# A change to a kernel

A Trainium2 kernel in raw Bass. Each change is traced through the code before it is run; then its result is given, and at the end why.

## The inputs

From the reference program:

~~~python
D_MODEL = 1024
BATCH = 1
SEQ = 256
DEPTH = 2
CHUNK = 64
Q_BLOCK = 128
HEAD_DIM = 64
SB_HEADS = 4
MLA_HEADS = 8
MLA_Q_RANK = 256
MLA_KV_RANK = 128
MLA_NOPE = 64
MLA_ROPE = 32
MLA_V = 64
ROPE_THETA = 10000.0
CK_HEADS = 4
CK_LEFT_CHUNKS = 8
REL_CLIP = 128
D_SB = SB_HEADS * HEAD_DIM
D_MLA = MLA_HEADS * MLA_V
D_CK = CK_HEADS * HEAD_DIM
D_MIX = D_SB + D_MLA + D_CK
IN_SIZES = (D_SB, D_SB, D_SB, MLA_Q_RANK, MLA_KV_RANK, MLA_ROPE, D_CK, D_CK, D_CK)
IN_COLS = sum(IN_SIZES)
IN_SPLITS = tuple(int(v) for v in np.cumsum(IN_SIZES)[:-1])
GROUP_SPLITS = (D_SB, D_SB + D_MLA)
D_FF = 2816
N_EXPERTS = 8
TOP_K = 2
N_DENSE = (DEPTH + 1) // 2
N_MOE = DEPTH // 2
EPS = 1e-6
NEG = -1e30
DEPTH_2 = 1
SSD_EXPAND = 2
D_INNER = SSD_EXPAND * D_MODEL
SSD_HEAD_DIM = 64
SSD_HEADS = D_INNER // SSD_HEAD_DIM
SSD_GROUPS = 8
D_STATE = 128
SSD_CONV = 4
SSD_CHUNK = 128
SSD_CONV_DIM = D_INNER + 2 * SSD_GROUPS * D_STATE
SSD_NORM_GROUP = D_INNER // SSD_GROUPS
ATTN_BLOCK = 128
def setup_inputs(seed=0):
    out = dict(first_inputs(seed))
    for name, value in second_inputs(seed + 1).items():
        if name != "x":
            out[name + "_2"] = value
    return out
def setup_inputs(seed=0):
    import zlib
    import numpy as np
    out = dict(_drawn_inputs(seed))
    spreads = {}
    factors = {'mla_q_norm': 2.801,
     'mla_q_qknorm': 3.122,
     'ck_q_qknorm': 3.772,
     'ck_k_qknorm': 3.929,
     'ssd_conv_b_2': 4.431,
     'q_norm_g_2': 8.0,
     'k_norm_g_2': 8.0,
     'ffn_conv_b_2': 4.606}
    for name, (base, spread) in spreads.items():
        noise = np.random.default_rng([zlib.crc32(name.encode()), seed]).standard_normal(out[name].shape)
        drawn = base * np.exp(spread * noise) if base else spread * noise
        out[name] = __import__('jax').numpy.asarray(drawn.astype(out[name].dtype))
    for name, factor in factors.items():
        out[name] = (out[name] * factor).astype(out[name].dtype)
    return out
~~~

## The kernel

This version passes the check below. Parts that the changes do not touch are left out, as marked.

~~~python
from contextlib import ExitStack, contextmanager
import numpy as np
import concourse.bass as bass
from concourse import mybir
F32 = mybir.dt.float32
FR = mybir.dt.float32r
I32 = mybir.dt.int32
ALU = mybir.AluOpType
ACT = mybir.ActivationFunctionType
AX = mybir.AxisListType
T, D, FF, NE = 256, 1024, 2816, 8
KT = D // 128
# ... lines 13 to 48 left out
def plan():
    p = ada(0, 0, 2048)
    for l in range(2):
        p += panels(f"in{l}", "w_in", (l,), KT, 0, IN1)
        mod = ada(0, 2048, 6144) if l == 0 else []
        p += mod[:GAPS[l][0]]
        p += panels(f"qup{l}", "w_q_up", (l,), 2, 0, 768)
        p += panels(f"kvup{l}", "w_kv_up", (l,), 1, 0, 1024)
        p += mod[GAPS[l][0]:]
        p += panels(f"out{l}", "w_out", (l,), KT, 0, D)
        if l == 0:
            ffn = gate_up("ffn", "ffn_w_gate", "ffn_w_up", (0,)) + down("ffnd", "ffn_w_down", (0,))
            mod = [("acc", "ada_w", (1,), [(k, c, 1024), (k + 1, c, 1024)]) for c in range(0, 6144, 1024)
                   for k in range(0, KT, 2)]
            for n, slot in enumerate(ffn):
                p += [slot] + (mod[n - 3:n - 2] if n > 2 else [])
# ... lines 65 to 135 left out
    def wait(self, *tokens):
        for tok in tokens:
            if tok is None:
                continue
            if isinstance(tok, list):
                self.wait(*tok)
                continue
            sem, v = tok
            if v > 0 and self.seen.get(id(sem), 0) < v:
                self.seen[id(sem)] = v
                self.prog.append(lambda e, sem=sem, v=v: e.wait_ge(sem, v))
# ... lines 147 to 156 left out
class Builder:
# ... lines 158 to 161 left out
        self.PE = Engine(sem("s_pe"), False)
        self.V = Engine(sem("s_dve"), True)
# ... lines 164 to 237 left out
    def accumulate(self, blocks, slot, loaded):
        g = blocks[0][1] // 1024
        acc = self.xn[:, g % 2, :]
# ... lines 241 to 246 left out
        if k == KT - 1:
# ... lines 248 to 253 left out
            def keep():
                self.free[7] = self.tt(self.mod[:, 1, 8 * g:8 * g + 8], self.ps[7][:, 0:8], self.col("ab1", 8 * g, 8),
# ... lines 256 to 312 left out
    def act(self, out, a, fn, *w, scale=1.0, bias=0.0, accum=None, **k):
        if fn == ACT.Copy:
            return self.A(lambda e: e.activation(out, a, fn, scale=scale), *w, **k)
        if accum is None:
            return self.A(lambda e: e.activation(out, a, fn, scale=scale, bias=bias), *w, **k)
        return self.A(lambda e: e.activation(out, a, fn, scale=scale, bias=bias, accum_out=accum), *w, **k)
# ... lines 319 to 376 left out
    def mod_part(self, layer, c0, c1, acc, turned):
        def turn(c, u, tok):
# ... lines 379 to 384 left out
            self.free[turned] = self.tt(self.mod[:, layer, j:j + 2], self.ps[turned][:, 0:2],
# ... lines 386 to 433 left out
    def norm_rows(self, x, xn, *w):
        for i in range(2):
            a = self.act(xn[:, i, :], x[:, i, :], ACT.Square, *w, accum=self.ssq[:, i:i + 1])
        r = self.rstd(self.rs[:, 0:2], self.ssq[:, 0:2], 2, D, a)
        one = self.ts(xn[:, 0, :], x[:, 0, :], self.rs[:, 0:1], None, ALU.mult)
        return [one, self.act(xn[:, 1, :], x[:, 1, :], ACT.Identity, r, scale=self.rs[:, 1:2])]
# ... lines 440 to 478 left out
        i, h0, n, S = job["i"], job["h0"], job["n"], job["S"]
# ... lines 480 to 487 left out
        i, h0, n, S = job["i"], job["h0"], job["n"], job["S"]
# ... lines 489 to 494 left out
        i, h0, n, S = job["i"], job["h0"], job["n"], job["S"]
# ... lines 496 to 529 left out
    def softmax_middle(self, bias, scale, nmax, den, rden):
        def middle(i, h0, n, S, ps, p, last, pair):
            for j in range(2):
                a = self.stt(p[:, j:n:2, :], ps[j][:, 0:n // 2 * S].rearrange("p (h s) -> p h s", h=n // 2), scale,
# ... lines 534 to 542 left out
    def sb_middle(self):
        def middle(i, h0, n, S, ps, z, last, pair):
            m01 = self.cst("sb01")[:, 256 - S:256].unsqueeze(1).to_broadcast([128, n, S])
            mneg = self.cst("sbneg")[:, 256 - S:256].unsqueeze(1).to_broadcast([128, n, S])
            t = self.sbuf2[:, 0:n * S].rearrange("p (h s) -> p h s", h=n)
            r = self.sbuf3[:, 0:n * S].rearrange("p (h s) -> p h s", h=n)
            for j in range(2):
                a = self.act(z[:, j:n:2, :], ps[j][:, 0:n // 2 * S].rearrange("p (h s) -> p h s", h=n // 2), ACT.Copy,
                             last, scale=0.125)
                self.free[pair[j]] = a
            self.act(t, z, ACT.Abs, self.V.t)
            self.act(t, t, ACT.Exp, scale=-1.0)
            b = self.act(t, t, ACT.Ln, bias=1.0)
            self.ts(r, z, 0.0, None, ALU.max, None, a)
            self.tt(t, t, r, ALU.add, b)
            self.tt(t, t, m01, ALU.mult)
            for h in range(n):
                a_, b_ = r[:, h, :][:, ::-1], t[:, h, :][:, ::-1]
                self.V(lambda e, a_=a_, b_=b_: e.tensor_tensor_scan(a_, b_, b_, 0.0, ALU.add, ALU.bypass), chain=(h == 0))
            self.tt(z, z, r, ALU.subtract)
            a = self.tt(z, z, mneg, ALU.add)
            return self.act(z, z, ACT.Exp, a)
        return middle
    def head_norms(self, vs, n, d, *w):
        self.A.wait(self.V.t)
        read = [None, None]
        for u, v in enumerate(vs):
            sq = (self.sbuf2, self.sbuf3)[u % 2][:, 0:n * d].rearrange("p (h d) -> p h d", h=n)
            a = self.act(sq, v, ACT.Square, read[u % 2], *w, chain=False)
            read[u % 2] = self.red(self.ssq[:, n * u:n * u + n], sq, ALU.add, a, chain=False)
        m = n * len(vs)
        self.rstd(self.rs[:, 0:m], self.ssq[:, 0:m], m, d, self.V.t)
        r = self.V.t
        for u, v in enumerate(vs):
            a = self.tt(v, v, self.rs[:, n * u:n * u + n].unsqueeze(2).to_broadcast([128, n, d]), ALU.mult, r, chain=False)
        return a
    def evac_v(self, dst):
        return lambda psum, tok: self.V(lambda e: e.tensor_copy(dst, psum), tok)
def rope(K, v, n, tmp):
    for h0 in range(0, n, 4):
        m = min(4, n - h0)
        x1, x2 = v[:, :, h0:h0 + m, 0:16], v[:, :, h0:h0 + m, 16:32]
        cos = K.cos[:, :, :].unsqueeze(2).to_broadcast([128, 2, m, 16])
        sin = K.sin[:, :, :].unsqueeze(2).to_broadcast([128, 2, m, 16])
        a, b, c, d = (tmp[:, q, 128 * (h0 // 4):128 * (h0 // 4) + 32 * m].rearrange("p (i h d) -> p i h d", i=2, h=m)
                      for q in range(4))
        K.tt(a, x1, cos, ALU.mult)
        K.tt(b, x2, sin, ALU.mult, chain=False)
        K.tt(c, x2, cos, ALU.mult, chain=False)
        K.tt(d, x1, sin, ALU.mult, chain=False)
        K.tt(x1, a, b, ALU.subtract)
        K.tt(x2, c, d, ALU.add, chain=False)
def rope_tables(K):
    ang, n, r = K.ang, K.angn, K.angr
    K.V(lambda e: e.tensor_copy(K.posf[:, :], K.posi[:, :]), K.t_in)
    for i in range(2):
        K.ts(ang[:, i, :], K.cst("invf"), K.posf[:, i:i + 1], None, ALU.mult)
    for dst, shift, quarter in ((K.sin, 0.0, 0.0), (K.cos, 0.25, float(np.float32(np.pi / 2)))):
        K.ts(n[:, :, :], ang[:, :, :], float(np.float32(1 / (2 * np.pi))), shift, ALU.mult, ALU.add)
        K.ts(n[:, :, :], n[:, :, :], MAGIC, None, ALU.add)
        K.ts(n[:, :, :], n[:, :, :], MAGIC, None, ALU.subtract)
        K.stt(r[:, :, :], n[:, :, :], -TWO_PI_1, ang[:, :, :], ALU.mult, ALU.add)
        K.stt(r[:, :, :], n[:, :, :], -TWO_PI_2, r[:, :, :], ALU.mult, ALU.add)
        K.stt(r[:, :, :], n[:, :, :], -TWO_PI_3, r[:, :, :], ALU.mult, ALU.add)
        K.ts(r[:, :, :], r[:, :, :], quarter, 3.1415925, ALU.add, ALU.min)
        a = K.ts(r[:, :, :], r[:, :, :], -3.1415925, None, ALU.max)
        K.V.wait(K.act(dst[:, :, :], r[:, :, :], ACT.Sin, a))
def prologue(K):
    t = 0
    for dst, src in ((K.colt[:, :], K.cols_d), (K.x[:, :, :], K.x_d.rearrange("(i p) d -> p i d", p=128)),
                     (K.posi[:, :], K.pos_d), (K.cstt[:, :], K.cst_d),
                     (K.rowt[:, :], K.rows_d[0].partition_broadcast(128))):
        K.SP.prog.append(lambda e, dst=dst, src=src: e.dma_start(dst, src).then_inc(K.s_in, 16))
        t += 16
    K.t_in = (K.s_in, t)
    for e in (K.V, K.A, K.PE):
        e.wait(K.t_in)
    K.t_cact = K.act(K.cact[:, :], K.col("c", 0, 8), ACT.Silu)
    K.split(K.cact[:, :], K.cs[:, :, 0], K.cs[:, :, 1], K.t_cact)
    K.t_cact = [K.V.t, K.A.t]
    K.split(K.col("router", 0, 64), K.rout[:, 0, :], K.rout[:, 1, :])
# ... lines 624 to 631 stand in the diff
        t = K.ts(v, psum, scale[:, j:j + 1], shift[:, j:j + 1], ALU.mult, ALU.add, tok, v_free[j % 4], chain=False)
        hi = K.act(K.hT[:, j, :], v, ACT.Copy, t, chain=False)
        def low():
            v_free[j % 4] = K.tt(K.hTl[:, j, :], v, K.hT[:, j, :].bitcast(F32), ALU.subtract, hi, chain=False)
        late.append(low)
        if len(late) > 2:
            late.pop(0)()
        return t
    if shift is None:
        evac = gained(K, K.hT, K.hTl, lambda j: scale[:, j:j + 1])
    K.to_t(lambda j, i: K.xn[:, i, 128 * j:128 * j + 128], KT, evac, r)
    for f in late:
        f()
    return K.V.t
def residual(K, gate):
    def evac(i, n0, n, psum, tok):
        xs = K.x[:, i, n0:n0 + n]
        if gate is None:
            return K.tt(xs, psum, xs, ALU.add, tok)
        t = K.rtmp[:, 0:n]
        a = K.tt(t, psum, gate[:, n0:n0 + n], ALU.mult, tok)
        K.tt(xs, xs, t, ALU.add)
        return a
    return evac
def gained(K, hi, lo, gain):
    return (lambda j, psum, tok: K.act(hi[:, j, :], psum, ACT.Identity, tok, scale=gain(j), chain=False),
            lambda j, psum, a: K.stt(lo[:, j, :], psum, gain(j), hi[:, j, :].bitcast(F32), ALU.mult, ALU.subtract, a,
                                     chain=False))
def hrows(K):
    return lambda k, i: (K.hT[:, k, 128 * i:128 * i + 128], K.hTl[:, k, 128 * i:128 * i + 128])
def evac_rows(K, dst):
    def f(i, n0, n, psum, tok):
        d = dst[:, i, n0:n0 + n]
        if i:
            return K.V(lambda e: e.tensor_copy(d, psum), tok, chain=False)
        return K.act(d, psum, ACT.Copy, tok, chain=False)
    return f
def mixer(K, l):
    W = K.work
    proj = W[:, 0:3904].rearrange("p (i n) -> p i n", i=2)
    sbq, sbk, ckq, ckk = (W[:, 3904 + 512 * q:4416 + 512 * q].rearrange("p (b t) -> p b t", b=2) for q in range(4))
    mkv = W[:, 5952:8000].rearrange("p (i n) -> p i n", i=2)
    mqT = W[:, 8000:10048].rearrange("p (b t) -> p b t", b=8)
    mkT = W[:, 10048:12096].rearrange("p (b t) -> p b t", b=8)
    mq = W[:, 12096:13632].rearrange("p (i n) -> p i n", i=2)
    kf = W[:, 13632:15168].rearrange("p (i n) -> p i n", i=2)
    bias = W[:, 16192:17216].rearrange("p (h s) -> p h s", h=4)
    o = K.xn
    V, A = K.V, K.A
    A.prog.append(lambda e: e.dma_start(bias, K.bias_d[:, l, :, :]).then_inc(K.s_bias, 16))
    t_bias = (K.s_bias, 16 * l + 16)
    if l:
        K.broadcast(K.gate, K.mod[:, l, 16:24], (0, 1), V.t, K.gate_free)
    K.lin_rows(f"in{l}", hrows(K), KT, IN1, evac_rows(K, proj), w=(V.t, A.t))
    V.wait(A.t)
    A.wait(V.t)
    SBQ, SBK, SBV, CQ, CKV, KPE, CKQ, CKK, CKV_ = 0, 256, 512, 768, 1024, 1152, 1184, 1440, 1696
    for i in range(2):
        K.act(K.sbuf2[:, 0:256], proj[:, i, CQ:CQ + 256], ACT.Square, accum=K.ssq[:, i:i + 1])
        t = K.act(K.sbuf2[:, 0:128], proj[:, i, CKV:CKV + 128], ACT.Square, accum=K.ssq[:, 2 + i:3 + i])
    K.ts(K.ssq[:, 2:4], K.ssq[:, 2:4], 2.0, None, ALU.mult, None, t)
    K.rstd(K.rs[:, 0:4], K.ssq[:, 0:4], 4, 256)
    for i in range(2):
        K.ts(proj[:, i, CQ:CQ + 256], proj[:, i, CQ:CQ + 256], K.rs[:, i:i + 1], None, ALU.mult)
        K.ts(proj[:, i, CKV:CKV + 128], proj[:, i, CKV:CKV + 128], K.rs[:, 2 + i:3 + i], None, ALU.mult)
    K.fill(GAPS[l][0])
    K.to_t(lambda j, i: proj[:, i, CQ + 128 * j:CQ + 128 * j + 128], 3,
           gained(K, K.low, K.lowl, lambda j: K.col(f"mq{l}", j) if j < 2 else K.col(f"mkv{l}")), V.t)
    t_low = [V.t, A.t]
    def evac_sb(dst):
        return lambda j, psum, tok: K.act(dst[:, j, :], psum, ACT.Copy, tok, chain=False)
    K.to_t(lambda j, i: proj[:, i, SBQ + 128 * j:SBQ + 128 * j + 128], 2, evac_sb(sbq))
    K.to_t(lambda j, i: proj[:, i, SBK + 128 * j:SBK + 128 * j + 128], 2, evac_sb(sbk))
    t_sb = [V.t, A.t]
    def heads64(b):
        return lambda h: b[64 * (h % 2):64 * (h % 2) + 64, h // 2, :]
    def out(c0, rden):
        def f(i, h0, n, psum, tok):
            d = o[:, i, c0 + h0 * 64:c0 + (h0 + n) * 64].rearrange("p (h d) -> p h d", h=n)
            if rden is None:
# ... lines 712 to 756 left out
    K.to_t(lambda j, i: mq[:, i, 96 * j:96 * j + 96], 8,
           lambda j, psum, tok: K.act(mqT[0:96, j, :], psum, ACT.Identity, tok, scale=K.col(f"gq{l}")[0:96, :], chain=False),
# ... lines 759 to 766 left out
    if l == 0:
        K.broadcast(K.gate, K.mod[:, l, 16:24], (0, 1), V.t, K.gate_free)
    A.wait(V.t)
    for i in range(2):
        for q, (a, b) in enumerate(((0, 256), (256, 768), (768, 1024))):
            t = K.act(K.sbuf2[:, 0:b - a], o[:, i, a:b], ACT.Square, accum=K.ssq[:, 3 * i + q:3 * i + q + 1],
                      scale=1.0 if b - a == 256 else float(np.sqrt(0.5)))
# ... lines 774 to 779 left out
    K.gate_free = V.t
def ffn_gate_up(K, key, lhs, tiles, hf, bank_sets=((0, 1), (2, 3))):
    K.turned = {}
    pending = []
    V, A = K.V, K.A
# ... lines 785 to 797 left out
        K.turned[c] = [V.t, A.t]
# ... lines 799 to 802 left out
        for which, part in enumerate("gu"):
# ... lines 804 to 829 left out
def ffn_down(K, key, lhs, tiles, banks, evac, between, defer=False):
# ... lines 831 to 845 left out
    K.hT_free = [last]
# ... lines 847 to 855 left out
    K.hT_free = []
    K.acc_free = [K.PE.t, K.PE.t]
    turn_last = ffn_gate_up(K, "ffn", hrows(K), 2, K.hf)
    ffn_down(K, "ffnd", lambda k, i: pair(K.hf, k, i), 2, (0, 1, 2, 3), residual(K, K.gate), {4: turn_last})
    K.gate_free = K.V.t
def routing(K):
    V = K.V
# ... lines 863 to 869 left out
    K.free[b] = V(lambda e: e.tensor_copy(lt, K.ps[0][0:8, 0:256]), last)
# ... lines 871 to 877 left out
    K.free[2] = V(lambda e: e.tensor_copy(lg, K.ps[2][:, 0:16].rearrange("p (i e) -> p i e", i=2)), last)
# ... lines 879 to 907 left out
    K.free[b] = V(lambda e: e.tensor_copy(K.count[:, :], K.ps[1][:, 16:24]))
    K.t_count = K.free[b]
    return sel, gat, rank
def moe(K):
    W, V, A, PE = K.moe_w, K.V, K.A, K.PE
# ... lines 913 to 920 left out
    shift = K.mod[:, 1, 24:32]
# ... lines 922 to 924 left out
    def gather(e, tile, u):
# ... lines 926 to 932 left out
        def pick(half):
            b = used[half] = next_bank()
            PE.wait(K.free[b], last["P"])
            for q in range(4):
                j = 4 * half + q
                for i in range(2):
                    last[half] = K.mm(K.ps[b][:, 128 * q:128 * q + 128], K.xn[:, i, 128 * j:128 * j + 128], P[:, u, i, :],
# ... lines 940 to 944 left out
        def high(half):
            v, b = view(half), used[half]
            for q in range(4):
                j = 4 * half + q
                t = K.act(v[:, q, :], K.ps[b][:, 128 * q:128 * q + 128], ACT.Identity, last[half], v_free[half],
                          scale=K.sc[:, j:j + 1], bias=shift[:, j:j + 1], chain=False)
# ... lines 951 to 992 left out
    K.pg_free = None
    K.hT_free = []
# ... lines 995 to 1005 left out
        K.queue = [n for n, p in enumerate(K.plan) if p[0] in (f"moe{e}g", f"moe{e}u", f"moe{e}d")]
# ... lines 1007 to 1012 left out
    K.queue = rest
    K.gate_free = V.t
def second_mix(K):
    W, B, V, A, PE = K.wa, K.wb, K.V, K.A, K.PE
# ... lines 1017 to 1024 left out
    def conv(dst, psum, tok, wname, taps, bname, b, n_blocks, *w):
        a = K.act(dst, psum, ACT.Identity, tok, *w, scale=K.col(wname, (taps - 1) * n_blocks + b), bias=K.col(bname, b))
# ... lines 1027 to 1039 left out
    row_sets = [[K.xn[:, 0, :].rearrange("p (i n) -> p i n", i=2), K.xn[:, 1, :].rearrange("p (i n) -> p i n", i=2),
# ... lines 1041 to 1058 left out
    K.act(tmp, tmp, ACT.Exp, scale=-1.0)
# ... lines 1060 to 1065 left out
    K.filler = project(0, 0, 3, (5, 4))
# ... lines 1067 to 1072 left out
    K.free[4] = K.tt(tmp[:, 0, :], K.ps[4][:, 64:96], acs[:, 0, :], ALU.subtract)
# ... lines 1074 to 1102 left out
        K.free[b] = K.act(Brow[:, 128 * q0:128 * q0 + 512], K.ps[b][:, :], ACT.Copy, last)
# ... lines 1104 to 1110 left out
        K.free[b] = K.act(st[:, g, :], K.ps[b][:, 0:256], ACT.Copy, last)
# ... lines 1112 to 1126 left out
        K.free[bc] = K.tt(cm[:, u % 2, :], K.ps[bc][:, 0:128], K.cst("m01T"), ALU.mult, last_c, chain=False)
# ... lines 1128 to 1131 left out
        K.free[bs] = a
# ... lines 1133 to 1149 left out
        K.free[by] = K.tt(y3, K.ps[by][:, 0:256].rearrange("p (h d) -> p h d", h=4), y3, ALU.add, last)
# ... lines 1151 to 1211 left out
        K.filler = project(g + 1, 0, 2, (7,)) if g < 2 else K.lin_narrow("ga", rows_of_h, 1024, evac_ga, (7,))
# ... lines 1213 to 1262 left out
def second_ffn(K, conv):
    W, V, A = K.moe_w, K.V, K.A
    norm_to_hT(K, K.col("n2", 0, 8), None, V.t)
# ... lines 1266 to 1268 left out
    K.turned = {}
# ... lines 1270 to 1297 left out
def build(nc, args):
    with ExitStack() as ctx:
        K = Builder(nc, ctx, args)
        sb = K.sb
        K.cstt = sb("cst", [128, NCST])
        K.colt = sb("cols", [128, NCOLS])
        K.rowt = sb("rows", [128, 96])
        K.x = sb("x", [128, 2, D])
        K.xn = sb("xn", [128, 2, D])
        with ExitStack() as c:
            K.att_w = c.enter_context(nc.sbuf_tensor("att_w", [128, 4096], F32))
        K.hT = sb("hT", [128, KT, T], FR)
        K.hTl = sb("hTl", [128, KT, T], FR)
        K.low = sb("low", [128, 4, T], FR)
        K.lowl = sb("lowl", [128, 4, T], FR)
        K.rout = sb("rout", [128, 2, 64], FR)
        K.posi = sb("posi", [128, 2], I32)
        K.posf = sb("posf", [128, 2])
        K.ang, K.angn, K.angr, K.cos, K.sin = (sb(n, [128, 2, 16]) for n in ("ang", "angn", "angr", "cos", "sin"))
        K.cact = sb("cact", [128, 8])
        K.cs = sb("cs", [128, 8, 2], FR)
        K.modrow_free = [None, None]
        K.mod = sb("mod", [128, 2, 48])
        K.sc = sb("sc", [128, 8])
        K.ssq = sb("ssq", [128, 32])
        K.rs = sb("rs", [128, 32])
        K.r_v = sb("r_v", [128, 32])
        K.r_t = sb("r_t", [128, 32])
        K.r_i = sb("r_i", [128, 32], I32)
        K.nm3, K.den3, K.rd3, K.lse3, K.wt3 = (sb(n, [128, 3, 2, 8]) for n in ("nm3", "den3", "rd3", "lse3", "wt3"))
        K.mx3, K.sm3 = (sb(n, [128, 2, 8]) for n in ("mx3", "sm3"))
        K.rt = sb("rt", [128, 144])
        K.count = sb("count", [128, 8], I32)
        K.dts = sb("dts", [128, 6, 2, 32])
        K.arow = sb("arow", [128, 32])
        K.gate = sb("gate", [128, D])
        K.modrow = K.gate[:, 0:512].rearrange("p (u c) -> p u c", u=2)
        K.cbm = sb("cbm", [128, 2, 128])
        aux = sb("aux", [128, 2560])
        K.rtmp = aux[:, 0:512]
        K.rtmp2 = aux[:, 512:1536].rearrange("p (b n) -> p b n", b=2)
        K.rtmp4 = aux[:, 512:1536].rearrange("p (b n) -> p b n", b=4)
        K.sbuf3 = aux[:, 512:1536]
        K.sbuf2 = aux[:, 1536:2560]
        K.diag = K.sbuf2.rearrange("p (j m) -> p j m", j=8)
        K.tb = 0
        K.diag_free = K.gate_free = K.filler = None
        with ExitStack() as c:
            K.work = c.enter_context(nc.sbuf_tensor("work", [128, 17216], F32))
        with ExitStack() as c:
            K.hf = [c.enter_context(nc.sbuf_tensor(n, [128, FT, T], FR)) for n in ("hf", "hfl")]
            K.moe_w = c.enter_context(nc.sbuf_tensor("ffn_w", [128, 5376], F32))
        with ExitStack() as c:
            K.xg = [c.enter_context(nc.sbuf_tensor(n, [128, 2, KT, 128], FR)) for n in ("xg", "xgl")]
            K.hf1 = [c.enter_context(nc.sbuf_tensor(n, [128, FT, 128], FR)) for n in ("hf1", "hf1l")]
        with ExitStack() as c:
            K.yT = [c.enter_context(nc.sbuf_tensor(n, [128, 16, T], FR)) for n in ("yT", "yTl")]
        K.wa = sb("wa", [128, 8192])
        K.wb = sb("wb", [128, 9024])
        def att_buffers(p, pT):
            K.sbuf, K.pT = p, pT
            K.p_free, K.pT_free = [None, None], [None, None]
        K.att_buffers = att_buffers
        def ffn_buffers(tiles):
            W, at = K.moe_w, 0 if tiles == 2 else 3328
            n = 1024 * tiles
            K.sil = W[:, at:at + n].rearrange("p (b i n) -> p b i n", b=2, i=tiles)
            K.hrow = W[:, at + n:at + 2 * n].rearrange("p (b i n) -> p b i n", b=2, i=tiles)
            K.sil_free = [[None, None], [None, None]]
            K.hrow_free = [[None, None], [None, None]]
        @contextmanager
        def when_over(e):
            engines = (K.PE, K.V, K.A, K.SP)
            for q in engines:
                q.wait(K.t_count)
            before = [(q, q.prog, q.n, dict(q.seen)) for q in engines]
            uses = list(K.uses)
            for q in engines:
                q.prog = []
            yield
            cnt = K.count[0:1, e:e + 1]
            for q, prog, n, seen in before:
                body, delta = q.prog, q.n - n
                q.prog, q.seen = prog, seen
                rings = [(s, 16 * a, 16 * (b - a)) for s, a, b in zip(K.ring_sem, uses, K.uses) if b > a] if q is K.SP else []
                def both(eng, body=body, own=[(q.sem, n, delta)] if delta else [], rings=rings):
                    v = eng.value_load(cnt, min_val=0, max_val=256)
                    with eng.If(v > 128):
                        for f in body:
                            f(eng)
                    with eng.Else():
                        for sem, had, more in own + rings:
                            eng.wait_ge(sem, had)
                            eng.sem_inc(sem, more)
# ... lines 1392 to 1402 stand in the diff
            K.all_wait()
            modulate(K, l, 3, f"nf{l}")
            norm_to_hT(K, K.sc, K.mod[:, l, 24:32], K.V.t)
            ffn_buffers(2 - l)
            spread = lambda l=l: K.broadcast(K.gate, K.mod[:, l, 40:48], ((6, 7), (4, 5))[l], K.V.t)
            K.soon += [None, None, None, spread]
            K.PE.wait(K.V.t, K.A.t)
            if l == 0:
                dense_ffn(K)
                assert not K.soon
            else:
                moe(K)
            K.all_wait()
        norm_to_hT(K, K.col("n1", 0, 8), None, K.V.t)
        conv = second_mix(K)
        second_ffn(K, conv)
        assert not K.queue and not K.ready
        out = K.out_d.rearrange("(i p) d -> p i d", p=128)
        K.SP.wait(K.V.t)
        K.SP.prog.append(lambda e: e.dma_start(out, K.x[:, :, :]).then_inc(K.s_out, 16))
        K.SP.wait((K.s_out, 16))
        block = ctx.enter_context(nc.Block())
        @block.sync
        def _(e):
            for f in K.SP.prog:
                f(e)
        @block.tensor
        def _(e):
            for f in K.PE.prog:
                f(e)
        @block.vector
        def _(e):
            for f in K.V.prog:
                f(e)
        @block.scalar
        def _(e):
            for f in K.A.prog:
                f(e)
def pack_stream(inputs):
    p = plan()
    off, total = offsets(p)
    out = np.empty(total * 128, np.float32)
    for (key, name, idx, blocks), o in zip(p, off):
        w = inputs[name][idx]
        n = sum(b[2] for b in blocks)
        dst = out[o * 128:(o + n) * 128].reshape(128, n)
        at = 0
        for k, c, m in blocks:
            dst[:, at:at + m] = w[128 * k:128 * k + 128, c:c + m]
            at += m
    return out
def pack_cols(i):
    out = np.zeros((128, NCOLS), np.float32)
    def put(name, v, at=0):
        v = v.reshape(-1, 128).T
        a = COLS[name][0] + at
        out[:, a:a + v.shape[1]] = v
    put("c", i["c"][0])
    for l in range(2):
        put(f"nm{l}", i["norm_mix"][l])
        put(f"nf{l}", i["norm_ffn"][l])
        put(f"ab{l}", i["ada_b"][l])
        put(f"mq{l}", i["mla_q_norm"][l])
        put(f"mkv{l}", i["mla_kv_norm"][l])
        put(f"gq{l}", np.pad(i["mla_q_qknorm"][l], (0, 32)))
        put(f"gk{l}", np.pad(i["mla_k_qknorm"][l], (0, 32)))
        put(f"cq{l}", np.tile(i["ck_q_qknorm"][l], 2))
        put(f"ck{l}", np.tile(i["ck_k_qknorm"][l], 2))
        put(f"go{l}", i["group_out_norm"][l])
    put("n1", i["norm1_g_2"][0])
    put("n2", i["norm2_g_2"][0])
    for s in range(4):
        put("cw", i["ssd_conv_w_2"][0, s], 32 * s)
    put("cb", i["ssd_conv_b_2"][0])
    put("sg", i["ssd_norm_g_2"][0])
    put("aq", np.tile(i["q_norm_g_2"][0], 2))
    put("ak", np.tile(i["k_norm_g_2"][0], 2))
    for s in range(3):
        put("fw", i["ffn_conv_w_2"][0, s], 44 * s)
    put("fb", i["ffn_conv_b_2"][0])
# ... lines 1483 to 1507 left out
~~~

## The check

Each version is built for the chip and then run in the instruction-level simulator with its race detector on. The run must end, and the outputs must be finite and agree with the reference within bounds. A version can fail by a data race, a semaphore race, a deadlock, NaN or inf, wrong values, a read of memory that it has not written, or a refusal by the build. The simulator fills memory that was never written with NaN and refuses most reads of bytes that still belong to an earlier tile. The race detector takes semaphore waits and drains, with what follows from them, as order. Queue order serves between TensorE's matmuls and transposes, except in the row-tile case below; on another engine it does not order a compute instruction's write after an earlier compute instruction's read, whatever the distance. It also counts as data races, when nothing orders them, two engines on one PSUM bank and 32-partition quadrant, reads included; two matmuls from different row tiles of one tiling mode into one bank and quadrant; and two Pool instructions in which different Q7 cores both read or both write the same 16 partitions, the cores being counted from each operand's start partition. A wait on an engine's compute instruction covers its earlier compute instructions. Most reads of SBUF or PSUM bytes last written under another tensor's name are refused, padding included.

## Change 1, to the kernel above

~~~diff
--- before.py
+++ after.py
@@ -624,8 +624,8 @@
     rope_tables(K)
 def modulate(K, layer, which, gain):
     return K.stt(K.sc[:, :], K.mod[:, layer, 8 * which + 8:8 * which + 16], 1.0, K.col(gain, 0, 8), ALU.add, ALU.mult)
-def norm_to_hT(K, scale, shift, *w):
-    r = K.norm_rows(K.x, K.xn, *w)
+def norm_to_hT(K, scale, shift, *w, normed=None):
+    r = normed or K.norm_rows(K.x, K.xn, *w)
     late, v_free = [], [None] * 4
     def evac(j, psum, tok):
         v = K.rtmp4[:, j % 4, :]
@@ -1392,11 +1392,12 @@
                 q.prog.append(both)
         K.when_over = when_over
         prologue(K)
+        normed = K.norm_rows(K.x, K.xn, K.V.t)
         K.filler = K.mod_part(0, 0, 2048, ((0, 0), (1, 0)), 2)
         K.fill_all()
         for l in range(2):
             modulate(K, l, 0, f"nm{l}")
-            norm_to_hT(K, K.sc, K.mod[:, l, 0:8], K.V.t)
+            norm_to_hT(K, K.sc, K.mod[:, l, 0:8], K.V.t, normed=None if l else normed)
             att_buffers(*(K.att_w[:, n:n + 2048].rearrange("p (b n) -> p b n", b=2) for n in (0, 2048)))
             K.filler = K.mod_part(0, 2048, 6144, ((7, 0),), 5) if l == 0 else None
             mixer(K, l)
~~~

### Trace

1. Hunks in order.
 - Hunk 1: `norm_to_hT` gains `normed=None`, and `r = normed or K.norm_rows(...)`. A supplied token list skips the two Squares, the rstd on `ssq`/`rs`, and the two scalings into `xn`.
 - Hunk 2a: after `prologue(K)`, `normed = K.norm_rows(K.x, K.xn, K.V.t)`. It touches `x`, `xn`, `ssq[:, 0:2]`, `rs[:, 0:2]` and the rstd scratch, and no bank.
 - Hunk 2b: the first `norm_to_hT` passes `normed=None if l else normed`. Layer 0 reuses the early tokens; layer 1 computes as before.

2. Are the early norm's inputs ready? `K.x` comes under `K.t_in`, and the prologue has `for e in (K.V, K.A, K.PE): e.wait(K.t_in)` before any use. The Squares also wait `K.V.t`. Each later instruction sits behind the statistics: `r = self.rstd(..., a)`, then `ts` with its default chaining, then the Identity with `r`. The returned list holds one V token and one A token, so it is truthy. Inputs are covered.

3. Does `xn` survive until the transposes? What now runs in between is `K.mod_part(0, 0, 2048, ((0, 0), (1, 0)), 2)` with `fill_all`, and then `modulate`, which writes `K.sc`. The printed writer into `xn` on a weight path is `accumulate`, `acc = self.xn[:, g % 2, :]`, for slots named "acc". The plan creates those with `ada_w (1,)` and places them among the layer 0 FFN slots, after `in0`, `qup0` and `out0`. The layer 0 modulation starts with `p = ada(0, 0, 2048)`. The printed final write of `mod_part` goes to `self.mod`, and `modrow` is a view of `gate`, not of `xn`. Some of its body is left out, but no printed line overwrites `xn` here.

4. What order did the skipped call provide? The old V stream for layer 0 was:
 - the last `mod` tt;
 - `modulate`, writing `K.sc` by stt;
 - rstd and the row 0 `ts`, chained by default;
 - the evac `ts`.
 The old Squares waited `K.V.t`, which at that point was the token of `modulate`. The rstd waited those Squares, so V had a wait covering `modulate` before any evac read `sc`. All of that is now emitted before `modulate`.

5. New V stream for layer 0: early norm, mod tts, `modulate`, then evac j=0. That evac is `K.ts(v, psum, scale[:, j:j + 1], shift[:, j:j + 1], ALU.mult, ALU.add, tok, v_free[j % 4], chain=False)`. With j=0, `v_free[0]` is None, so the only token is `tok`, from PE. `chain=False` omits the wait on V's previous instruction: `head_norms` has to pass `r` explicitly beside `chain=False` after its rstd. Does `tok` imply that `modulate` finished?

6. PE before the first transposes is given `r`, which is `normed`: V's row 0 scaling and A's row 1 scaling, both older than `modulate`. A bank's free token could add a V wait, but `K.free[turned]` from `mod_part` is a mod tt, again older. No printed token issued after `modulate` reaches PE. The `K.V.t` still in the call lands in `*w`, which is used only inside the `norm_rows` call that the `or` now skips. The body of `to_t` is left out; after the lambda that reads `K.xn`, its passed arguments are `KT, evac, r`.

7. Numbers: let `modulate` have V semaphore value m. The two newest things known to V at evac 0 are m-1, from `modulate`'s own chain, and PE's transpose, whose history also stops at or below m-1. `sc[:, 0:1]` is therefore written at m and read at m+1 with no wait for m. The Trainium skill's VectorE page says the drain does not make a same-engine read-after-write safe, and measures this very shape: a [P,1] operand written just before reads stale without a semaphore. The operand here is such a scalar.

8. Is `shift` exposed too? `mod[:, 0, 0:8]` is written by tts before `modulate`, whose default chain waits V's predecessor, and a wait covers earlier instructions. That operand stays ordered. Evac j=1 has `v_free[1]` None and its own `chain=False`, so it carries the same hole in `sc[:, 1:2]`. By j=3 the `low()` calls add waits on `hi`, an A instruction that follows evac 0, but that is too late for column 0.

9. Layer 1 and the later `norm_to_hT` calls have `normed` None, so the chain of step 4 remains. No new operand kinds, bytes or semaphores appear; a build refusal or deadlock has no source in these lines.

10. Forecast: the finding is a read of `K.sc` by the first evacuation on VectorE with nothing ordering it after `modulate`. It holds in the emitted waits on every schedule, so the race detector should meet it before any value comparison. The residual doubt is an unseen wait inside `to_t`.

Verdict before the run: it fails with a data race (chance of passing: 8 in 100).

### Result

The version failed with a data race.

~~~text
RaceCondition: Single-core race (core 0)
READ(sc) without proper synchronization with prior op WRITE(sc) which is DVE instruction #70, but this READ is only synchronized with DVE instructions through #69.
Prior Instruction I-20007 : DVE TensorScalarPtr wait:S[s_dve]>=69 out=[dt.float32@sc_set:[[8, 128], [1, 8]]] in=[dt.float32@mod_set+8:[[96, 128], [1, 8]], 1, dt.float32@cols_set+8:[[600, 128], [1, 8]]] op0=AluOpType.add reverse0=False op1=AluOpType.mult reverse1=False apply_transpose=False is_tensor_scalar_addr=False is_scalar_tensor_tensor=True is_tensor_tensor_scan=False negate_second_output=False  update:S[s_dve]++1
Current Instruction I-20009 : DVE TensorScalarPtr wait:S[s_pe]>=25 out=[dt.float32@aux_set+512:[[2560, 128], [1, 256]]] in=[dt.float32@ps4_set:[[512, 128], [1, 256]], dt.float32@sc_set:[[8, 128], [1, 1]], dt.float32@mod_set:[[96, 128], [1, 1]]] op0=AluOpType.mult reverse0=False op1=AluOpType.add reverse1=False apply_transpose=False is_tensor_scalar_addr=False is_scalar_tensor_tensor=False is_tensor_tensor_scan=False negate_second_output=False  update:S[s_dve]++1
~~~

## Trying a fix

Step 7 found it: `modulate` is DVE instruction #70, writing `sc`; I-20009 is evac j=0, waiting only `s_pe` >= 25, and its read is synchronized with DVE only through #69. The repair tried makes VectorE wait for the token in `*w`, which `normed` leaves unused. Placed in `norm_to_hT`, it covers every column.

~~~diff
--- before.py
+++ after.py
@@ -627,4 +627,5 @@
 def norm_to_hT(K, scale, shift, *w, normed=None):
     r = normed or K.norm_rows(K.x, K.xn, *w)
+    K.V.wait(*w)
     late, v_free = [], [None] * 4
     def evac(j, psum, tok):
~~~

`K.V.wait(*w)` puts a wait for #70 in VectorE's stream before any evacuation, so all reads of `sc` are ordered. In the other calls the chained statistics already cover that token. No deadlock arises, since #70 stands earlier in the same stream. The remaining doubt is a left-out part of `mod_part` or `to_t` that also relied on the late Squares, such as a ScalarE read of the `aux` scratch. Chance of passing: 88 in 100.

The patched version passed the check.

The pass confirms that the added wait closes the race on `sc` and that the early norm brings in no second fault the check can see; the patched version was not run on a chip. The patch cures the fault. It gives up no part of the change: the early `norm_rows` stays, and in the changed call VectorE waits only for its own earlier `modulate`. The guess that left-out code relied on the late Squares did not come true in this run. The printed code shows no other read that the change left unordered.

## Why change 1 failed

The rule that decides the case is in the message and in the Trainium skill's VectorE page: queue order does not protect a read after write between two of VectorE's compute instructions. Before the change, the Squares' wait on `K.V.t`, followed by the rstd's wait on the Squares, protected the evacuations.

A chip is exposed too. No printed line makes the transposes wait for `modulate`, so their semaphore may already be met and the evacuation may directly follow it. The page's stale [P,1] scalar was written by `tensor_reduce`; this exact pair was not run on a chip.

The trace in hindsight. The forecast was right, and by the real cause. Steps 4 to 7 decided it and hold; the m and m-1 of step 7 are the message's two DVE counts. Step 8 recounts well: the third append pops the first `low()`, so its wait on `hi` precedes the evacuation at j=3. Steps 5 and 6 leaned on the left-out `to_t` and on the left-out detail of `chain=False`; the message settles that neither adds a wait on `modulate`. The patched version's pass agrees with step 3, that the early `xn` survives. The trace named no second fault, and the run showed none.

To carry over. When a change moves a computation ahead of a write and drops its later call, look for the waits that call supplied, and check each `chain=False` reader of the written tile, scalar operands included, for a token of its own, or an earlier wait in its engine's stream, that covers the write.
